# A change to a kernel

A Trainium2 kernel in raw Bass. Each change is traced through the code before it is run; then its result is given, and at the end why.

## The inputs

From the reference program:

~~~python
D_MODEL = 1024
BATCH = 1
SEQ = 1024
DEPTH = 2
GRID_W = 64
CTX_LEN = 256
RET_HEADS = 8
RET_DK = 64
RET_DV = 64
QK_WIDTH = RET_HEADS * RET_DK
RET_WIDTH = RET_HEADS * RET_DV
CONV_CH = 512
CONV_WIDTH = 31
MIX_WIDTH = RET_WIDTH + CONV_CH
D_FF = 4 * D_MODEL
CHUNK = 128
ROPE_BASE = 10000.0
LN_EPS = 1e-5
DEEPNORM_ALPHA = (2 * DEPTH) ** 0.25
DEEPNORM_BETA = (8 * DEPTH) ** -0.25
Q_OFF = 0
K_OFF = Q_OFF + QK_WIDTH
V_OFF = K_OFF + QK_WIDTH
G_OFF = V_OFF + RET_WIDTH
A_OFF = G_OFF + RET_WIDTH
B_OFF = A_OFF + CONV_CH
IN_WIDTH = B_OFF + CONV_CH
kernel_name = 'hybrid_retention_conformer_dit'
_drawn_inputs = setup_inputs
def setup_inputs(seed: int = 0) -> dict:
    key = jax.random.key(seed)
    ks = jax.random.split(key, 22)
    f32 = jnp.float32
    def nrm(k, shape, s):
        return jax.random.normal(k, shape, f32) * s
    base_rate = jnp.log(-jnp.log1p(-(2.0 ** (-5.0 - jnp.arange(RET_HEADS, dtype=f32)))))
    v_scale = jnp.ones((IN_WIDTH,), f32).at[V_OFF:G_OFF].set(DEEPNORM_BETA)
    return {
        'x': nrm(ks[0], (BATCH, SEQ, D_MODEL), 1.0),
        'c': nrm(ks[1], (BATCH, D_MODEL), 1.0),
        'ctx': nrm(ks[2], (BATCH, CTX_LEN, D_MODEL), 1.0),
        'c_ctx': nrm(ks[3], (D_MODEL,), 1.0),
        'w_ada': nrm(ks[4], (DEPTH, D_MODEL, 6 * D_MODEL), 0.5 * D_MODEL ** -0.5),
        'b_ada': nrm(ks[5], (DEPTH, 6 * D_MODEL), 0.01),
        'w_in': nrm(ks[6], (DEPTH, D_MODEL, IN_WIDTH), D_MODEL ** -0.5) * v_scale,
        'ret_log_rate_fwd': base_rate + nrm(ks[7], (DEPTH, RET_HEADS), 0.1),
        'ret_log_rate_bwd': base_rate + nrm(ks[8], (DEPTH, RET_HEADS), 0.1),
        'ret_gn_w': 1.0 + nrm(ks[9], (DEPTH, RET_WIDTH), 0.02),
        'ret_gn_b': nrm(ks[10], (DEPTH, RET_WIDTH), 0.02),
        'conv_w': nrm(ks[11], (DEPTH, CONV_WIDTH, CONV_CH), CONV_WIDTH ** -0.5),
        'conv_b': nrm(ks[12], (DEPTH, CONV_CH), 0.02),
        'conv_ln_w': 1.0 + nrm(ks[13], (DEPTH, CONV_CH), 0.02),
        'conv_ln_b': nrm(ks[14], (DEPTH, CONV_CH), 0.02),
        'w_out': nrm(ks[15], (DEPTH, MIX_WIDTH, D_MODEL), DEEPNORM_BETA * MIX_WIDTH ** -0.5),
        'ln1_w': 1.0 + nrm(ks[16], (DEPTH, D_MODEL), 0.02),
        'ln1_b': nrm(ks[17], (DEPTH, D_MODEL), 0.02),
        'w_ff1': nrm(ks[18], (DEPTH, D_MODEL, D_FF), D_MODEL ** -0.5),
        'w_ff2': nrm(ks[19], (DEPTH, D_FF, D_MODEL), DEEPNORM_BETA * D_FF ** -0.5),
        'ln2_w': 1.0 + nrm(ks[20], (DEPTH, D_MODEL), 0.02),
        'ln2_b': nrm(ks[21], (DEPTH, D_MODEL), 0.02),
    }
def setup_inputs(seed=0):
    import zlib
    import numpy as np
    out = dict(_drawn_inputs(seed))
    spreads = {}
    factors = {'b_ada': 6.312,
     'ret_log_rate_fwd': 22.648,
     'ret_log_rate_bwd': 22.712,
     'ret_gn_w': 41.925,
     'ret_gn_b': 41.938,
     'conv_b': 8.0,
     'conv_ln_w': 34.129,
     'conv_ln_b': 34.402}
    for name, (base, spread) in spreads.items():
        noise = np.random.default_rng([zlib.crc32(name.encode()), seed]).standard_normal(out[name].shape)
        drawn = base * np.exp(spread * noise) if base else spread * noise
        out[name] = jnp.asarray(drawn.astype(out[name].dtype))
    for name, factor in factors.items():
        out[name] = (out[name] * factor).astype(out[name].dtype)
    return out
~~~

## The kernel

This version passes the check below. Parts that the changes do not touch are left out, as marked.

~~~python
from contextlib import ExitStack
import numpy as np
import concourse.bass as bass
from concourse import mybir
from concourse.alu_op_type import AluOpType as ALU
F32 = mybir.dt.float32
F32R = mybir.dt.float32r
ACT = mybir.ActivationFunctionType
AX = mybir.AxisListType
P = 128
D = 1024
KT = D // P
DEPTH = 2
CTX_TILES, LAT_TILES = 2, 8
NT = CTX_TILES + LAT_TILES
NTOK = NT * P
HEADS, DK = 8, 64
PAIRS = HEADS // 2
CONV = 512
TAPS = 31
# ... lines 21 to 26 left out
K_SCALE = DK ** -0.5
UNIT = 1024
BLK = 256
NBLK = FF // BLK
RING = 6
IN_UNITS, OUT_UNITS = 24, 8
LAYER_UNITS = IN_UNITS + OUT_UNITS + 4 * NBLK
UT = REACH + CTX_TILES * P + 2 * REACH + LAT_TILES * P + REACH
def tiles_of(layer):
    return list(range(0 if layer < DEPTH - 1 else CTX_TILES, NT))
def chunks_of(layer):
    lat = [(CTX_TILES, 4), (CTX_TILES + 4, 4)]
    return ([(0, CTX_TILES)] if layer < DEPTH - 1 else []) + lat
# ... lines 40 to 46 stand in the diff
ADA_OWN = list(range(ADA_FIRST, 6))
ADA_PIECES_FIRST = ADA_FIRST * KT
ADA_PIECES_OWN = len(ADA_OWN) * KT
# ... lines 50 to 55 stand in the diff
    steps = []
# ... lines 57 to 72 stand in the diff
    finished, stored, pause, consumed, fetches = [], [], 3, False, [5]
    def load_units(count):
        for u, _ in loads[:count]:
            plan.append(("load", u))
# ... lines 77 to 82 left out
    while n < len(steps) or posts or len(valued) < PAIRS * len(tiles) or pieces or finished or stored:
# ... lines 84 to 106 left out
        else:
            late = n > len(steps) + 1
            following = [x for x in ready if x not in scored][:1]
            for x in following:
                plan.append(("scores", *x, late))
                scored.add(x)
            for p, t in now:
                plan.append(("values", p, t, late))
# ... lines 115 to 121 stand in the diff
                if t == run_order(layer, p)[-1]:
                    taps.append((p, 0))
            plan.append(("evac", evacs[0]))
# ... lines 125 to 144 stand in the diff
            ct, a = taps.pop(0)
            b = a
            while b < len(chain) and room > 0:
                room -= P * chunks_of(layer)[chain[b][1]][1] // 2
# ... lines 149 to 156 left out
        elif pieces:
# ... lines 158 to 161 left out
            if k == KT - 1:
                finished.append(s)
                pause = 2
        if n == 3:
            plan.append(("masks",))
# ... lines 167 to 172 stand in the diff
    dist = i[None, :] - i[:, None]
    cols = np.stack([-(i + 1), -(P - i), -(P - 1 - i), -i], axis=1)
    inv = np.power(f(10000.0), -(np.arange(DK // 4, dtype=f) / f(DK // 4))).astype(f)
# ... lines 176 to 180 left out
    rope = np.stack([np.concatenate([one, cos]), np.concatenate([0 * one, sin])], axis=1)
    rope = rope.reshape(NT, P, 2, DK // 2).transpose(1, 0, 2, 3)
    const = np.concatenate([np.eye(P, dtype=f), -np.maximum(dist, 0), -np.maximum(-dist, 0), cols], axis=1)
    return {"const_cols": np.ascontiguousarray(const, dtype=f),
            "const_rope": np.ascontiguousarray(rope, dtype=f)}
def layer_counts(l):
# ... lines 187 to 192 stand in the diff
        1: "kdec_done mask_arg mask_exp zero_set",
        2: "dec_op one_added",
# ... lines 195 to 198 left out
    }
    counts = {name: k for k, names in each.items() for name in names.split()}
# ... lines 201 to 211 stand in the diff
    for name in "h_done relu_done h_sq h_high h_split".split():
        counts[name] = hidden
    for name in "y_done y_gated y_read".split():
# ... lines 215 to 218 left out
def build(nc, x, c, ctx, c_ctx, w_ada, b_ada, w_in, rate_f, rate_b, gn_w, gn_b, conv_w, conv_b,
          cln_w, cln_b, w_out, ln1_w, ln1_b, w_ff1, w_ff2, ln2_w, ln2_b, const_cols, const_rope, out):
    es = ExitStack()
    with es:
# ... lines 223 to 229 left out
        g_d = nc.dram_tensor("gate_rows", (DEPTH, NTOK, 512), F32, kind="Internal").ap()
        cv_d = nc.dram_tensor("conv_columns", (DEPTH, 4, P, NTOK), F32, kind="Internal").ap()
        x_d = nc.dram_tensor("residual_rows", (LAT_TILES * P, D), F32, kind="Internal").ap()
# ... lines 233 to 236 left out
        x_hi, x_lo = x_hl[:, 0], x_hl[:, 1]
# ... lines 238 to 259 left out
        ident = keep(P)
# ... lines 261 to 280 left out
        X = work[:, XA:YA].rearrange("p (t d) -> p t d", d=D)
# ... lines 282 to 286 left out
        v_sb = m(NT, P)
        qk_t = m(NT, 2, P)
        rope = m(NT, 2, DK // 2)
        qk_raw = m(2, 2 * P)
        qk_rot = m(2, 2 * P)
        rot_tmp = m(2 * P)
        v_dec = m(2 * P)
        g_out = m(2, P)
# ... lines 295 to 307 left out
        rows = y(2, 512)
# ... lines 309 to 322 left out
        banks = [es.enter_context(nc.psum_tensor(f"bank{i}", [P, 512], F32)) for i in range(8)]
        ps_proj = banks[0:PROJ_BANKS]
        ps_tr, ps_u = banks[4][:, 0:2 * P], banks[4][:, 2 * P:]
# ... lines 326 to 341 left out
        S = {name: sem(name) for name in counts}
        S.update({name: [sem(f"{name}{i}") for i in range(2)] for name in pairs})
        def counted_before(l):
            base = {name: 0 for name in S}
            for before in range(l):
                for part in layer_counts(before):
                    for name, count in part.items():
                        base[name] += count
# ... lines 350 to 355 stand in the diff
            if u < IN_UNITS:
                kind, i = group = group_of_unit(u)
                if kind == "AB":
                    at = (5, 4)[u - UNIT_OF[group]] * 512 + i * P
                    return [(slice(0, UNIT), w_in[l, :, at:at + P].rearrange("(k p) n -> p k n", p=P))]
                parts = []
                for kk in range(2):
                    k = 2 * (u - UNIT_OF[group]) + kk
                    w = w_in[l, k * P:(k + 1) * P, :]
                    src = w[:, 0:4 * 512].rearrange("p (s c) -> p s c", s=4)[:, :, i * P:(i + 1) * P]
# ... lines 366 to 386 left out
        def slot(s, part):
            if s < 4:
                return (w_hi, w_lo)[part][:, s, :]
            return (h_hi, h_lo)[part][:, :, :].rearrange("p a b -> p (a b)")[:, (s - 4) * UNIT:(s - 3) * UNIT]
# ... lines 391 to 396 left out
        def unit_released(eng, l, u):
            s0 = BEFORE[l]
            if u < IN_UNITS:
                kind, i = group = group_of_unit(u)
                part = u - UNIT_OF[group]
# ... lines 402 to 408 stand in the diff
                if part < 3:
                    eng.wait_ge(w_used, 18 * l + 12 + 3 * g + part + 1)
                else:
                    eng.wait_ge(S["z_done"], s0["z_done"] + (g + 1) * len(tiles_of(l)))
# ... lines 413 to 443 left out
        def split_low(pool, l, u):
# ... lines 445 to 447 left out
            nc.gpsimd.tensor_tensor(slot(s, 1), raw[:, un % 2, :], slot(s, 0).bitcast(F32), ALU.subtract).then_inc(w_ready, 1)
        def three_passes(out_ps, hi, lo, whi, wlo, first, last):
# ... lines 450 to 456 stand in the diff
                if first_tile and k % 2 == 0:
# ... lines 458 to 465 stand in the diff
        def in_chunks(l, which):
            chunks = chunks_of(l)
# ... lines 468 to 510 left out
        def ln_source_ready(eng, l, which, t_last):
            if which:
                eng.wait_ge(S["ln1_done"], BEFORE[l]["ln1_done"] + tiles_of(l).index(t_last) + 1)
            elif l:
                eng.wait_ge(S["ln2_done"], BEFORE[l - 1]["ln2_done"] + tiles_of(l - 1).index(t_last) + 1)
            else:
                eng.wait_ge(x_in[[CTX_TILES - 1, CTX_TILES + 3, NT - 1].index(t_last)], 16)
        def conv_ranges(l):
            lat = 2 * REACH + CTX_TILES * P
            runs = [(CTX_TILES * P, 512, lat), (CTX_TILES * P + 512, 512, lat + 512)]
# ... lines 521 to 528 stand in the diff
        block = es.enter_context(nc.Block())
        @block.sync
        def _(sp):
            sp.dma_start(ident, const_cols[:, 0:P]).then_inc(const_in, 16)
# ... lines 533 to 570 left out
            for l in range(DEPTH):
# ... lines 572 to 583 left out
                sp.dma_start(dist, const_cols[:, P:3 * P].rearrange("p (a b) -> p a b", b=P)).then_inc(S["rope_in"], 16)
                sp.dma_start(rope, const_rope).then_inc(S["rope_in"], 16)
# ... lines 586 to 627 stand in the diff
                            sp.wait_ge(S["conv_op"], s0["conv_op"] + (ct + 1) * TAPS * R)
                            c0 = conv_ranges(l)[0][0]
                            sp.dma_start(cv_d[l, ct, :, c0:], acc[:, c0:]).then_inc(S["cv_st"], 16)
# ... lines 631 to 641 left out
                def residual(j):
# ... lines 643 to 646 left out
                    if l:
                        src = x_d[(t - CTX_TILES) * P:(t - CTX_TILES + 1) * P, :]
                    elif t < CTX_TILES:
                        src = ctx[0, t * P:(t + 1) * P, :]
                    else:
                        src = x[0, (t - CTX_TILES) * P:(t - CTX_TILES + 1) * P, :]
# ... lines 653 to 659 stand in the diff
                    if j == 4:
                        modulation(l, 1, S["mod2_in"])
                    sp.wait_ge(S["mix_a"], s0["mix_a"] + j - 1)
                    gates_of(j)
# ... lines 664 to 706 left out
        def _(pe):
# ... lines 708 to 717 left out
            def transpose_step(l, which, j):
# ... lines 719 to 725 left out
                for i in range(n):
                    mm = nc.tensor.transpose(tr_bank(which, j)[:, i * P:(i + 1) * P], X[:, t0 + i, k * P:(k + 1) * P], ident)
                mm.then_inc(S["tr_in"], 1)
            for l in range(DEPTH):
# ... lines 730 to 744 stand in the diff
                    s, cols = slot_of(l, u), slice(t0 * P, (t0 + nt) * P)
                    if t == run_order(l, p)[0]:
                        pe.wait_ge(w_ready, l * LAYER_UNITS + u + 1)
                    for k in range(KT):
                        if kind == "B" and p == 0:
                            pe.wait_ge(S["split_in"], s0["split_in"] + KT * t + k + 1)
                        wc, o = slice(k * P, (k + 1) * P), out_ps[:, 0:nt * P]
                        nc.tensor.matmul(o, slot(s, 0)[:, wc], x_hi[:, k, cols], start=k == 0, stop=False)
                        nc.tensor.matmul(o, slot(s, 0)[:, wc], x_lo[:, k, cols], start=False, stop=False)
                        mm = nc.tensor.matmul(o, slot(s, 1)[:, wc], x_hi[:, k, cols], start=False, stop=k == KT - 1)
# ... lines 755 to 764 left out
                for a in plan:
                    if a[0] == "proj":
                        i = a[1]
# ... lines 768 to 793 stand in the diff
                        pe.wait_ge(S["qd_done"], s0["qd_done"] + r + 1)
                        if late:
                            pe.wait_ge(S["evac_q"], s0["evac_q"] + n * PAIRS)
# ... lines 797 to 799 left out
                        nc.tensor.matmul(ps_scores(r, late), qk_t[:, t, 1, :], q_diag[:, r % 2, :], start=True, stop=True).then_inc(S["score_done"], 1)
                    elif a[0] == "values":
                        _, p, t, late = a
# ... lines 803 to 814 left out
                        nc.tensor.matmul(ps_o[:, P:3 * P], qk_t[:, t, 0, :], s_diag[:, r % 2, :], start=True, stop=True).then_inc(S["val_done"], 1)
                    elif a[0] == "ada":
                        _, s, k = a
# ... lines 818 to 824 left out
                for st in range(n + 3):
                    if st < n:
                        pe.wait_ge(S["cv_in"][st % 2], s0["cv_in"] + 16 * (st // 2 + 1))
                        if st >= 2:
# ... lines 829 to 835 stand in the diff
                            pe.wait_ge(S["conv_op"], s0["conv_op"] + 4 * TAPS * len(chunks))
                        for ct in range(4):
                            mm = nc.tensor.transpose(ps_c[st % 2][:, ct * P:(ct + 1) * P], cv_in[:, st % 2, ct, :], ident)
                        mm.then_inc(S["cvt_done"], 1)
                    j = st - 2
                    if 0 <= j < n:
# ... lines 842 to 845 left out
                        for k in range(KT):
                            mm = nc.tensor.transpose(ps_m[k // 4][:, (k % 4) * P:(k % 4 + 1) * P], X[:, T[j], k * P:(k + 1) * P], ident)
# ... lines 848 to 932 left out
        def _(act):
# ... lines 934 to 955 left out
            for l in range(DEPTH):
# ... lines 957 to 962 left out
                for j in range(N_IN0):
# ... lines 964 to 967 left out
                    if l and j in (4, 12):
# ... lines 969 to 975 stand in the diff
                        split_high(act, l, a[1], None)
                    elif a[0] == "ada_load":
                        _, s, k = a
# ... lines 979 to 999 left out
                    elif a[0] == "evac":
                        i = a[1]
                        kind, p, t = steps[i]
                        ps = ps_proj[i % PROJ_BANKS]
                        if kind == "A":
# ... lines 1005 to 1037 stand in the diff
                            r64 = slice(h * DK, (h + 1) * DK)
                            last = nc.scalar.activation(kv_u[r64, t, :, :], ps_u[r64, h * P:(h + 1) * P].rearrange("p (a b) -> p a b", b=DK), ACT.Copy)
                        last.then_inc(S["u_evac"], 1)
                    elif a[0] == "scores":
                        _, p, t, late = a
# ... lines 1043 to 1049 stand in the diff
                        last.then_inc(S["qd_done"], 1)
                    elif a[0] == "values":
                        _, p, t, late = a
                        r = row_of(l, p, t)
                        act.wait_ge(S["scan_op"], s0["scan_op"] + 2 * NT * (p + 1))
                        if r >= 2:
                            act.wait_ge(S["val_done"], s0["val_done"] + r - 1)
# ... lines 1057 to 1155 left out
        def _(pool):
# ... lines 1157 to 1160 left out
            for l in range(DEPTH):
# ... lines 1162 to 1165 left out
                pool.wait_ge(S["split_in"], s0["split_in"] + N_IN0)
                if l:
# ... lines 1168 to 1191 stand in the diff
                            pool.wait_ge(S["rot_done"], s0["rot_done"] + 2 * q)
                        for e in range(2):
                            nc.gpsimd.tensor_tensor(dst[:, :, :, e], src[:, :, :, e], cos, ALU.mult).then_inc(S["rot_part"], 1)
                            nc.gpsimd.tensor_tensor(tmp[:, :, :, e], src[:, :, :, 1 - e], sin, ALU.mult).then_inc(S["rot_part"], 1)
# ... lines 1196 to 1210 stand in the diff
                        o = X[:, T[j], 0:512]
                        if j == 0:
                            pool.wait_ge(S["rows_in"], s0["rows_in"] + 32)
                        pool.wait_ge(S["gn_norm"], s0["gn_norm"] + j + 1)
                        nc.gpsimd.tensor_tensor(o, o, rows[:, 0, :], ALU.mult).then_inc(S["gn_aff"], 1)
                        pool.wait_ge(S["gn_aff"], s0["gn_aff"] + 2 * j + 1)
                        nc.gpsimd.tensor_tensor(o, o, rows[:, 1, :], ALU.add).then_inc(S["gn_aff"], 1)
# ... lines 1218 to 1274 left out
        def _(dve):
# ... lines 1276 to 1280 left out
            def ada_bias(s):
                dve.wait_ge(ada_used, KT * (s + 1))
                dve.wait_ge(bias_in, 64 * max(s + 1, ADA_FIRST))
                for q in range(4):
                    row = ada_bias_rows(s, q)
                    last = nc.vector.tensor_tensor(row, ada_bank(s)[32 * q:32 * q + 2, 0:2 * P], row, ALU.add)
# ... lines 1287 to 1313 left out
            for l in range(DEPTH):
                s0, T = BEFORE[l], tiles_of(l)
                n = len(T)
                for s in range(0 if l else ADA_FIRST):
                    dve.wait_ge(mod_turned, s + 1)
                    turned = banks[s][:, 0:2 * P].rearrange("p (b q r) -> p b q r", b=2, r=32)[:, :, :, 0:2].rearrange("p b q c -> p c q b")
# ... lines 1320 to 1327 left out
                nc.vector.memset(u_t[:, :, 0:REACH], 0.0)
                mid = REACH + CTX_TILES * P
# ... lines 1330 to 1336 stand in the diff
                B_ORDER = [1, 0] + list(range(NT - 1, CTX_TILES - 1, -1))
                for a in plan:
                    if a[0] == "evac" and steps[a[1]][0] == "A":
                        i = a[1]
# ... lines 1341 to 1347 stand in the diff
                        nc.vector.tensor_tensor(u_t[:, ct % 2, at:at + nt * P], ps_proj[i % PROJ_BANKS][:, 0:nt * P], sig[:, 0:nt * P], ALU.mult).then_inc(S["glu_done"], 1)
                    elif a[0] == "ada_row":
                        ada_bias(a[1])
                    elif a[0] == "masks":
# ... lines 1352 to 1355 left out
                        for h in range(HEADS):
                            link(nc.vector.tensor_scalar(masks[:, h, :], dist[:, 1, :], decay[:, 1, h:h + 1], None, ALU.mult))
                            last = nc.vector.scalar_tensor_tensor(masks[:, h, :], dist[:, 0, :], decay[:, 0, h:h + 1], masks[:, h, :], ALU.mult, ALU.add)
# ... lines 1359 to 1383 left out
                    elif a[0] == "values":
# ... lines 1385 to 1395 left out
                        for h in range(2):
                            last = nc.vector.scalar_tensor_tensor(both[:, h, :], by_dir[:, h, 0, :], q_dec[:, 2 * p + h, 0:1], both[:, h, :], ALU.mult, ALU.add)
# ... lines 1398 to 1420 left out
                                nc.vector.tensor_scalar(acc_ps, taps_in, wcol, cb[:, ct:ct + 1], ALU.mult, ALU.add).then_inc(S["conv_op"], 1)
# ... lines 1422 to 1424 left out
                                nc.vector.scalar_tensor_tensor(into, taps_in, wcol, acc_ps, ALU.mult, ALU.add).then_inc(S["conv_op"], 1)
# ... lines 1426 to 1447 left out
                def low_part(j):
                    dve.wait_ge(S["mix_hi"], s0["mix_hi"] + j + 1)
                    cols = slice(T[j] * P, (T[j] + 1) * P)
                    for half in range(2):
                        last = nc.vector.tensor_tensor(x_lo[:, 4 * half:4 * half + 4, cols], banks[half][:, :].rearrange("p (a b) -> p a b", b=P),
# ... lines 1453 to 1583 left out
~~~

## The check

Each version is built for the chip and then run in the instruction-level simulator with its race detector on. The run must end, and the outputs must be finite and agree with the reference within bounds. A version can fail by a data race, a semaphore race, a deadlock, NaN or inf, wrong values, a read of memory that it has not written, or a refusal by the build. The simulator fills memory that was never written with NaN and refuses most reads of bytes that still belong to an earlier tile.

## Change 1, to the kernel above

~~~diff
--- before.py
+++ after.py
@@ -40,7 +40,8 @@
 def run_order(layer, i):
     runs = list(range(len(chunks_of(layer))))
     return runs[1:] + runs[:1] if layer == 0 and i else runs
-GROUPS = [("AB", 0), ("AB", 1), ("Q", 0), ("AB", 2), ("Q", 1), ("AB", 3), ("Q", 2), ("Q", 3)]
+GROUPS = [("AB", 0), ("AB", 1), ("Q", 0), ("AB", 2), ("Q", 1), ("Q", 2), ("AB", 3), ("Q", 3)]
+IN_HALVES = (3,)
 UNIT_OF = {group: sum(2 if kind == "AB" else 4 for kind, _ in GROUPS[:i]) for i, group in enumerate(GROUPS)}
 PROJ_BANKS = 3
 ADA_FIRST = 2
@@ -50,6 +51,8 @@
 def conv_chain(layer):
     lat = len(chunks_of(layer)) - 2
     return [(tap, r) for r in (*range(lat, lat + 2), *range(lat)) for tap in range(TAPS)]
+def last_kind(group):
+    return "G" if group[1] in IN_HALVES else "Q"
 def mix_in_plan(layer):
     tiles = tiles_of(layer)
     runs = len(chunks_of(layer))
@@ -57,16 +60,18 @@
     for kind, i in GROUPS:
         if kind == "AB":
             steps += [(half, i, r) for r in run_order(layer, i) for half in "BA"]
+        elif i in IN_HALVES:
+            steps += [("K", i, t) for t in range(NT)] + [("G", i, t) for t in tiles]
         else:
             steps += [(kind, i, t) for t in range(NT)]
     def last_step(u):
         group = max((g for g in GROUPS if UNIT_OF[g] <= u), key=UNIT_OF.get)
-        kind = group[0] if group[0] == "Q" else "BA"[u - UNIT_OF[group]]
+        kind = last_kind(group) if group[0] == "Q" else "BA"[u - UNIT_OF[group]]
         return max(n for n, st in enumerate(steps) if st[:2] == (kind, group[1]))
     loads = [(u, 0 if u < RING else last_step(u - RING)) for u in range(4, IN_UNITS + 4)]
     chain = conv_chain(layer)
     group_end = {last_step(UNIT_OF[g] + (1 if g[0] == "AB" else 3)) for g in GROUPS}
-    plan, evacs, posts, ready = [], list(range(len(steps))), [i for i, st in enumerate(steps) if st[0] == "Q"], []
+    plan, evacs, posts, ready = [], list(range(len(steps))), [i for i, st in enumerate(steps) if st[0] in "QKG"], []
     scored, valued, scanned, evac_at, taps = set(), set(), set(), {}, []
     n = 0
     pieces = [(s, k) for s in (() if layer else ADA_OWN) for k in range(KT)]
@@ -115,7 +120,7 @@
                 valued.add(ready.pop(0))
         while evacs and evacs[0] <= n:
             kind, p, t = steps[evacs[0]]
-            if kind == "Q" and p and t in tiles and (p - 1, t) not in valued:
+            if kind in "QK" and p and t in tiles and (p - 1, t) not in valued:
                 break
             if kind == "A":
                 assert all(ct > p - 2 for ct, _ in taps)
@@ -125,20 +130,22 @@
             evac_at[evacs.pop(0)] = n
         if n < len(steps):
             load_units(behind)
-        short = n < len(steps) and steps[n][0] != "Q" and chunks_of(layer)[steps[n][2]][1] < 4
+        short = n < len(steps) and steps[n][0] in "AB" and chunks_of(layer)[steps[n][2]][1] < 4
         k = 0
         while posts and k < 2 and evac_at.get(posts[0], n) < n - short:
             kind, p, t = steps[posts[0]]
             plan.append(("post", posts.pop(0)))
             k += 1
-            if t == NT - 1:
+            if t == NT - 1 and kind in "QK":
                 plan.append(("scan", p))
                 assert not p or all((p - 1, u) in valued for u in tiles)
-                ready += [(p, u) for u in tiles]
+                ready += [(p, u) for u in tiles if kind == "Q"]
+            if kind == "G":
+                ready.append((p, t))
         room = 6 * 2 * P
         if n + 1 < len(steps):
             kind, _, t = steps[n + 1]
-            room = 7 * 2 * P // (1 if t in tiles else 2) if kind == "Q" else 3 * P * chunks_of(layer)[t][1]
+            room = 7 * 2 * P // (1 if kind == "Q" and t in tiles else 2) if kind in "QKG" else 3 * P * chunks_of(layer)[t][1]
         if n < len(steps) and steps[n][0] == "A":
             room -= 2 * P
         while taps and room > 0:
@@ -167,6 +174,17 @@
         n += 1
     assert not taps and not loads
     return steps, plan
+def step_counts(layer, steps):
+    tiles = tiles_of(layer)
+    def before(counted):
+        return [sum(counted(*st) for st in steps[:i]) for i in range(len(steps) + 1)]
+    return {
+        "B": before(lambda kind, i, t: kind == "B"),
+        "A": before(lambda kind, i, t: kind == "A"),
+        "rope": before(lambda kind, i, t: kind in "QKG"),
+        "kv": before(lambda kind, i, t: kind in "QK"),
+        "gate": before(lambda kind, i, t: kind == "G" or kind == "Q" and t in tiles),
+        "turned": before(lambda kind, i, t: kind in "QKG" and t in tiles)}
 def shape_constants():
     f = np.float32
     i = np.arange(P, dtype=f)
@@ -187,6 +205,7 @@
     n = len(tiles_of(l))
     runs = len(chunks_of(l))
     conv_steps, q_tiles, ret_steps = 4 * runs, PAIRS * NT, PAIRS * n
+    roped, turned = q_tiles + len(IN_HALVES) * n, ret_steps + len(IN_HALVES) * n
     t_in, t_mlp = (1 + runs if l else runs) * KT, runs * KT
     hidden, shares = 2 * runs * NBLK, 2 * n * NBLK
     each = {
@@ -201,11 +220,11 @@
     counts.update(
         small_in=96 if l else 32, mod2_in=64, conv_in=112, rope_in=32, rows_in=32, grow_in=32, gate_in=64, gate2_in=32, ln2_in=32, cv_st=64,
         tr_in=t_in + t_mlp, hi_in=t_in + t_mlp, mod_in=t_in + t_mlp, split_in=t_in + t_mlp, gn_aff=2 * n,
-        proj_done=2 * conv_steps + q_tiles, post_evac=ret_steps,
+        proj_done=2 * conv_steps + roped, post_evac=turned, qk_ready=roped, post_done=roped,
         sig_done=conv_steps, glu_done=conv_steps, conv_op=4 * TAPS * runs, scan_op=2 * NT * PAIRS,
-        rot_part=4 * q_tiles, rot_done=2 * q_tiles,
+        rot_part=4 * roped, rot_done=2 * roped,
         z_done=2 * n, z_read=2 * n)
-    for name in "qk_ready v_ready vdec_done u_done u_evac".split():
+    for name in "v_ready vdec_done u_evac".split():
         counts[name] = q_tiles
     for name in "evac_q qd_done sd_done score_done prob_done val_done comb_a comb_b comb_done".split():
         counts[name] = ret_steps
@@ -350,6 +369,7 @@
             return base
         BEFORE = [counted_before(l) for l in range(DEPTH)]
         PLANS = [mix_in_plan(l) for l in range(DEPTH)]
+        COUNTS = [step_counts(l, PLANS[l][0]) for l in range(DEPTH)]
         def group_of_unit(u):
             return max((g for g in GROUPS if UNIT_OF[g] <= u), key=UNIT_OF.get)
         def unit_parts(l, u):
@@ -402,7 +422,7 @@
                 if kind == "Q" and part < 3:
                     eng.wait_ge(w_used, 18 * l + 3 * i + part + 1)
                 else:
-                    last_use = ("Q" if kind == "Q" else "BA"[part], i)
+                    last_use = (last_kind(group) if kind == "Q" else "BA"[part], i)
                     eng.wait_ge(S["proj_done"], s0["proj_done"] + 1 + max(n for n, st in enumerate(PLANS[l][0]) if st[:2] == last_use))
             else:
                 g, part = (u - IN_UNITS) // 4, u % 4
@@ -450,7 +470,7 @@
             nc.tensor.matmul(out_ps, hi, whi, start=first, stop=False)
             nc.tensor.matmul(out_ps, hi, wlo, start=False, stop=False)
             return nc.tensor.matmul(out_ps, lo, whi, start=False, stop=last)
-        def project(pe, l, u0, t, out_ps, first_tile, last_tile, done, part=slice(0, 512)):
+        def project(pe, l, u0, t, out_ps, first_tile, last_tile, done, part=slice(0, 512), outer=False):
             cols = slice(t * P, (t + 1) * P)
             for k in range(KT):
                 u = u0 + k // 2
@@ -458,8 +478,12 @@
                     pe.wait_ge(w_ready, l * LAYER_UNITS + u + 1)
                 wc = slice((k % 2) * 512 + part.start, (k % 2) * 512 + part.stop)
                 s = slot_of(l, u)
-                mm = three_passes(out_ps[:, part], x_hi[:, k, cols], x_lo[:, k, cols], slot(s, 0)[:, wc], slot(s, 1)[:, wc],
-                                  k == 0, k == KT - 1)
+                whi, wlo = (slot(s, half)[:, wc] for half in range(2))
+                out = out_ps[:, part]
+                if outer:
+                    whi, wlo = (w.rearrange("p (a b) -> p a b", b=P)[:, 0::3, :] for w in (whi, wlo))
+                    out = out_ps[:, 0:2 * P].rearrange("p (a b) -> p a b", b=P)
+                mm = three_passes(out, x_hi[:, k, cols], x_lo[:, k, cols], whi, wlo, k == 0, k == KT - 1)
                 if last_tile and k in (1, 3, 5):
                     mm.then_inc(w_used, 1)
             mm.then_inc(done, 1)
@@ -521,8 +545,6 @@
             return ([(0, CTX_TILES * P, 0)] if l < DEPTH - 1 else []) + runs
         def has_query(l, t):
             return t in tiles_of(l)
-        def queries_before(l, q):
-            return sum(has_query(l, i % NT) for i in range(q))
         def row_of(l, p, t):
             T = tiles_of(l)
             return p * len(T) + T.index(t)
@@ -586,42 +608,51 @@
                 if l == 0:
                     sp.wait_ge(mod_turned, ADA_FIRST)
                     ada_bias_load(ADA_FIRST)
-                def rows_of(j):
+                def o_rows_of(j):
                     t = T[j]
                     sp.dma_start(X[:, t, 0:512], o_d[l, t * P:(t + 1) * P, :]).then_inc(S["o_in"][j % 2], 16)
+                def cv_rows_of(j):
+                    t = T[j]
                     sp.dma_start(cv_in[:, j % 2, :, :], cv_d[l, :, :, t * P:(t + 1) * P].rearrange("c p n -> p c n")).then_inc(S["cv_in"][j % 2], 16)
                 def gates_of(j):
                     t = T[j]
                     sp.dma_start(g_in[:, j % 2, :], g_d[l, t * P:(t + 1) * P, :]).then_inc(S["g_in"][j % 2], 16)
                 steps, plan = PLANS[l]
-                q = 0
+                gate_at, roped = COUNTS[l]["gate"], COUNTS[l]["rope"][-1]
+                last_post = max(a[1] for a in plan if a[0] == "post")
+                last_taps = max(i for i, a in enumerate(plan) if a[0] == "taps")
+                first_rows = max(n * (PAIRS - 1) + 2, min(row_of(l, *a[1:3]) for a in plan[last_taps:] if a[0] == "values"))
                 R = len(conv_ranges(l))
                 for a in plan:
                     if a[0] == "fetch":
                         fetch_behind(sp, l, a[1])
-                    if a[0] == "evac" and steps[a[1]][0] == "Q":
+                    if a[0] == "evac" and gate_at[a[1] + 1] > gate_at[a[1]]:
                         _, p, t = steps[a[1]]
-                        if has_query(l, t):
-                            sp.wait_ge(S["evac_q"], s0["evac_q"] + queries_before(l, q) + 1)
-                            sp.dma_start(g_d[l, t * P:(t + 1) * P, p * P:(p + 1) * P], g_out[:, q % 2, :]).then_inc(S["g_st"][q % 2], 16)
-                        q += 1
+                        g = gate_at[a[1]]
+                        sp.wait_ge(S["evac_q"], s0["evac_q"] + g + 1)
+                        sp.dma_start(g_d[l, t * P:(t + 1) * P, p * P:(p + 1) * P], g_out[:, g % 2, :]).then_inc(S["g_st"][g % 2], 16)
                     if a[0] == "values":
                         _, p, t, late = a
                         r = row_of(l, p, t)
                         sp.wait_ge(S["comb_done"], s0["comb_done"] + r + 1)
                         sp.dma_start(o_d[l, t * P:(t + 1) * P, p * P:(p + 1) * P], o_out[:, r % 2, :]).then_inc(S["o_st"][r % 2], 16)
-                        if r == n * (PAIRS - 1) + 2:
-                            sp.wait_ge(S["conv_op"], s0["conv_op"] + 4 * TAPS * R)
-                            sp.wait_ge(S["cv_st"], s0["cv_st"] + 64)
-                            sp.wait_ge(S["scan_op"], s0["scan_op"] + 2 * NT * PAIRS)
-                            sp.wait_ge(S["u_done"], s0["u_done"] + NT * PAIRS)
-                            for par in range(2):
-                                sp.wait_ge(S["g_st"][par], s0["g_st"] + 16 * (n * PAIRS // 2))
-                        if r - n * (PAIRS - 1) in (2, 3):
-                            sp.wait_ge(S["o_st"][r % 2], s0["o_st"] + 16 * (r // 2))
-                            rows_of(r % 2)
-                            gates_of(r % 2)
-                            sp.dma_start(rows[:, r % 2, :], (gn_w, gn_b)[r % 2][l].partition_broadcast(P)).then_inc(S["rows_in"], 16)
+                        if r in (first_rows, first_rows + 1):
+                            j = r - first_rows
+                            if j == 0:
+                                sp.wait_ge(S["conv_op"], s0["conv_op"] + 4 * TAPS * R)
+                                sp.wait_ge(S["cv_st"], s0["cv_st"] + 64)
+                            sp.wait_ge(S["o_st"][j], s0["o_st"] + 16 * (n * (PAIRS - 1) // 2 + 1))
+                            o_rows_of(j)
+                    if a == ("post", last_post):
+                        sp.wait_ge(S["post_done"], s0["post_done"] + roped)
+                        sp.wait_ge(S["conv_op"], s0["conv_op"] + 4 * TAPS * R)
+                        sp.wait_ge(S["cv_st"], s0["cv_st"] + 64)
+                        for par in range(2):
+                            sp.wait_ge(S["g_st"][par], s0["g_st"] + 16 * (n * PAIRS // 2))
+                        for j in range(2):
+                            cv_rows_of(j)
+                            gates_of(j)
+                            sp.dma_start(rows[:, j, :], (gn_w, gn_b)[j][l].partition_broadcast(P)).then_inc(S["rows_in"], 16)
                     if a[0] == "taps":
                         _, ct, a0, a1 = a
                         if a1 == TAPS * R:
@@ -653,7 +684,8 @@
                     sp.dma_start(X[:, t, :], src).then_inc(S["res_in"][j % 2], 16)
                 for j in range(2, n):
                     sp.wait_ge(S["cvt_done"], s0["cvt_done"] + j - 1)
-                    rows_of(j)
+                    o_rows_of(j)
+                    cv_rows_of(j)
                     if j == 2:
                         for cd in range(2):
                             sp.dma_start(gate_row[:, cd, :], ada_d[l, cd, 2 * D:2 * D + 512].partition_broadcast(P)).then_inc(S["grow_in"], 16)
@@ -730,15 +762,15 @@
                 s0, T = BEFORE[l], tiles_of(l)
                 n = len(T)
                 steps, plan = PLANS[l]
-                qn, bs, as_ = ([sum(st[0] == kind for st in steps[:i]) for i in range(len(steps) + 1)] for kind in "QBA")
+                counted = COUNTS[l]
                 def project_step(i):
                     kind, p, t = steps[i]
                     out_ps = ps_proj[i % PROJ_BANKS]
-                    if kind == "Q":
+                    if kind in "QKG":
                         if (p, t) == (0, 0):
                             pe.wait_ge(S["split_in"], s0["split_in"] + N_IN0)
-                        project(pe, l, UNIT_OF["Q", p], t, out_ps[:, :], t == 0, t == NT - 1, S["proj_done"],
-                                slice(0, 512) if has_query(l, t) else slice(P, 3 * P))
+                        project(pe, l, UNIT_OF["Q", p], t, out_ps[:, :], kind != "G" and t == 0, kind != "K" and t == NT - 1, S["proj_done"],
+                                slice(P, 3 * P) if kind == "K" or not has_query(l, t) else slice(0, 512), kind == "G")
                         return
                     u = UNIT_OF["AB", p] + "BA".index(kind)
                     t0, nt = chunks_of(l)[t]
@@ -768,26 +800,31 @@
                         if i < PROJ_BANKS:
                             continue
                         j = i - PROJ_BANKS
-                        if steps[j][0] == "Q" and has_query(l, steps[j][2]):
-                            pe.wait_ge(S["evac_q"], s0["evac_q"] + queries_before(l, qn[j + 1]))
-                        elif steps[j][0] == "Q":
-                            pe.wait_ge(S["v_ready"], s0["v_ready"] + qn[j + 1])
+                        if steps[j][0] == "G" or steps[j][0] == "Q" and has_query(l, steps[j][2]):
+                            pe.wait_ge(S["evac_q"], s0["evac_q"] + counted["gate"][j + 1])
+                        elif steps[j][0] in "QK":
+                            pe.wait_ge(S["v_ready"], s0["v_ready"] + counted["kv"][j + 1])
                         elif steps[j][0] == "B":
-                            pe.wait_ge(S["sig_done"], s0["sig_done"] + bs[j + 1])
+                            pe.wait_ge(S["sig_done"], s0["sig_done"] + counted["B"][j + 1])
                         else:
-                            pe.wait_ge(S["glu_done"], s0["glu_done"] + as_[j + 1])
+                            pe.wait_ge(S["glu_done"], s0["glu_done"] + counted["A"][j + 1])
                         project_step(i)
                     elif a[0] == "post":
-                        q = qn[a[1]]
-                        pe.wait_ge(S["rot_done"], s0["rot_done"] + 2 * (q + 1))
-                        pe.wait_ge(S["vdec_done"], s0["vdec_done"] + q + 1)
-                        if q:
-                            pe.wait_ge(S["u_evac"], s0["u_evac"] + q)
-                        src = qk_rot[:, q % 2, :]
-                        if has_query(l, steps[a[1]][2]):
-                            for h in range(2):
-                                nc.tensor.transpose(ps_tr[:, h * P:(h + 1) * P], src[:, h * P:(h + 1) * P], ident)
-                        nc.tensor.matmul(ps_u[:, 0:2 * P], src[:, P:2 * P], v_dec, start=True, stop=True).then_inc(S["u_done"], 1)
+                        kind, _, t = steps[a[1]]
+                        rope_at, kv_at, turned_at = (counted[name][a[1]] for name in ("rope", "kv", "turned"))
+                        pe.wait_ge(S["rot_done"], s0["rot_done"] + 2 * (rope_at + 1))
+                        if kv_at:
+                            pe.wait_ge(S["u_evac"], s0["u_evac"] + kv_at)
+                        if turned_at:
+                            pe.wait_ge(S["post_evac"], s0["post_evac"] + turned_at)
+                        src = qk_rot[:, rope_at % 2, :]
+                        if has_query(l, t):
+                            for h in {"Q": (0, 1), "K": (1,), "G": (0,)}[kind]:
+                                mm = nc.tensor.transpose(ps_tr[:, h * P:(h + 1) * P], src[:, h * P:(h + 1) * P], ident)
+                        if kind != "G":
+                            pe.wait_ge(S["vdec_done"], s0["vdec_done"] + kv_at + 1)
+                            mm = nc.tensor.matmul(ps_u[:, 0:2 * P], src[:, P:2 * P], v_dec, start=True, stop=True)
+                        mm.then_inc(S["post_done"], 1)
                     elif a[0] == "scores":
                         _, p, t, late = a
                         r = row_of(l, p, t)
@@ -829,7 +866,7 @@
                             pe.wait_ge(S["cnorm"], s0["cnorm"] + st - 1)
                         elif st == 0:
                             pe.wait_ge(S["evac_q"], s0["evac_q"] + n * PAIRS)
-                            pe.wait_ge(S["post_evac"], s0["post_evac"] + n * PAIRS)
+                            pe.wait_ge(S["post_evac"], s0["post_evac"] + counted["turned"][-1])
                             pe.wait_ge(S["u_evac"], s0["u_evac"] + NT * PAIRS)
                             pe.wait_ge(S["prob_done"], s0["prob_done"] + n * PAIRS)
                             pe.wait_ge(S["comb_done"], s0["comb_done"] + n * PAIRS)
@@ -969,7 +1006,7 @@
                         load(l, 2 + (j > 4))
                     modulate_step(l, 0, j)
                 steps, plan = PLANS[l]
-                qn, bs, as_ = ([sum(st[0] == kind for st in steps[:i]) for i in range(len(steps) + 1)] for kind in "QBA")
+                counted = COUNTS[l]
                 R = len(conv_ranges(l))
                 for a in plan:
                     if a[0] == "load":
@@ -1005,33 +1042,36 @@
                             continue
                         act.wait_ge(S["proj_done"], s0["proj_done"] + i + 1)
                         if kind == "B":
-                            if bs[i]:
-                                act.wait_ge(S["glu_done"], s0["glu_done"] + bs[i])
+                            if counted["B"][i]:
+                                act.wait_ge(S["glu_done"], s0["glu_done"] + counted["B"][i])
                             w = chunks_of(l)[t][1] * P
                             nc.scalar.activation(sig[:, 0:w], ps[:, 0:w], ACT.Sigmoid).then_inc(S["sig_done"], 1)
                         else:
-                            q = qn[i]
-                            if q >= 2:
-                                act.wait_ge(S["rot_done"], s0["rot_done"] + 2 * (q - 1))
-                            own = slice(0 if has_query(l, t) else P, 2 * P)
-                            nc.scalar.activation(qk_raw[:, q % 2, own], ps[:, own], ACT.Copy).then_inc(S["qk_ready"], 1)
-                            if p:
-                                act.wait_ge(S["vdec_done"], s0["vdec_done"] + q - NT + 1)
-                                if t in T:
-                                    act.wait_ge(S["val_done"], s0["val_done"] + row_of(l, p - 1, t) + 1)
-                            nc.scalar.activation(v_sb[:, t, :], ps[:, 2 * P:3 * P], ACT.Copy).then_inc(S["v_ready"], 1)
-                            if has_query(l, t):
-                                stored = queries_before(l, q)
-                                if stored >= 2:
-                                    act.wait_ge(S["g_st"][q % 2], s0["g_st"] + 16 * (stored // 2))
-                                nc.scalar.activation(g_out[:, q % 2, :], ps[:, 3 * P:4 * P], ACT.Copy).then_inc(S["evac_q"], 1)
+                            rope_at, kv_at, g = (counted[name][i] for name in ("rope", "kv", "gate"))
+                            if rope_at >= 2:
+                                act.wait_ge(S["rot_done"], s0["rot_done"] + 2 * (rope_at - 1))
+                            own = slice(P if kind == "K" or not has_query(l, t) else 0, P if kind == "G" else 2 * P)
+                            nc.scalar.activation(qk_raw[:, rope_at % 2, own], ps[:, own], ACT.Copy).then_inc(S["qk_ready"], 1)
+                            if kind != "G":
+                                if p:
+                                    act.wait_ge(S["vdec_done"], s0["vdec_done"] + kv_at - NT + 1)
+                                    if t in T:
+                                        act.wait_ge(S["val_done"], s0["val_done"] + row_of(l, p - 1, t) + 1)
+                                nc.scalar.activation(v_sb[:, t, :], ps[:, 2 * P:3 * P], ACT.Copy).then_inc(S["v_ready"], 1)
+                            if kind != "K" and has_query(l, t):
+                                if g >= 2:
+                                    act.wait_ge(S["g_st"][g % 2], s0["g_st"] + 16 * (g // 2))
+                                gate = ps[:, P:2 * P] if kind == "G" else ps[:, 3 * P:4 * P]
+                                nc.scalar.activation(g_out[:, g % 2, :], gate, ACT.Copy).then_inc(S["evac_q"], 1)
                     elif a[0] == "post":
                         i = a[1]
                         kind, p, t = steps[i]
-                        q = qn[i]
-                        act.wait_ge(S["u_done"], s0["u_done"] + q + 1)
+                        act.wait_ge(S["post_done"], s0["post_done"] + counted["rope"][i] + 1)
                         if has_query(l, t):
-                            nc.scalar.activation(qk_t[:, t, :, :], ps_tr.rearrange("p (a b) -> p a b", b=P), ACT.Copy).then_inc(S["post_evac"], 1)
+                            own = {"Q": slice(0, 2), "K": slice(1, 2), "G": slice(0, 1)}[kind]
+                            nc.scalar.activation(qk_t[:, t, own, :], ps_tr.rearrange("p (a b) -> p a b", b=P)[:, own, :], ACT.Copy).then_inc(S["post_evac"], 1)
+                        if kind == "G":
+                            continue
                         if p:
                             act.wait_ge(S["scan_op"], s0["scan_op"] + 2 * NT * p)
                         for h in range(2):
@@ -1043,7 +1083,8 @@
                         r = row_of(l, p, t)
                         if r >= 2:
                             act.wait_ge(S["score_done"], s0["score_done"] + r - 1)
-                        act.wait_ge(S["post_evac"], s0["post_evac"] + r + 1)
+                        own_post = max(i for i, st in enumerate(steps) if st[0] in "QG" and st[1:] == (p, t))
+                        act.wait_ge(S["post_evac"], s0["post_evac"] + counted["turned"][own_post + 1])
                         for h in range(2):
                             r64 = slice(h * DK, (h + 1) * DK)
                             last = nc.scalar.activation(q_diag[r64, r % 2, h * P:(h + 1) * P], qk_t[r64, t, 0, :], ACT.Copy)
@@ -1168,24 +1209,25 @@
                     pool.wait_ge(x_st, 32)
                 nc.gpsimd.memset(diag_both, 0.0).then_inc(S["zero_set"], 1)
                 steps, plan = PLANS[l]
-                q = 0
+                counted = COUNTS[l]
                 for a in plan:
                     if a[0] == "load":
                         split_low(pool, l, a[1])
-                    elif a[0] == "evac" and steps[a[1]][0] == "Q":
-                        _, p, t = steps[a[1]]
+                    elif a[0] == "evac" and steps[a[1]][0] in "QKG":
+                        kind, p, t = steps[a[1]]
+                        q, kv_at = counted["rope"][a[1]], counted["kv"][a[1]]
                         if q == 0:
                             pool.wait_ge(S["rope_in"], s0["rope_in"] + 32)
                             pool.wait_ge(S["kdec_done"], s0["kdec_done"] + 1)
                         pool.wait_ge(S["qk_ready"], s0["qk_ready"] + q + 1)
                         if q >= 2:
-                            pool.wait_ge(S["u_done"], s0["u_done"] + q - 1)
+                            pool.wait_ge(S["post_done"], s0["post_done"] + q - 1)
                         src = qk_raw[:, q % 2, :].rearrange("p (h f e) -> p h f e", h=4, e=2)
                         dst = qk_rot[:, q % 2, :].rearrange("p (h f e) -> p h f e", h=4, e=2)
                         tmp = rot_tmp.rearrange("p (h f e) -> p h f e", h=4, e=2)
-                        if not has_query(l, t):
-                            src, dst, tmp = (piece[:, 2:] for piece in (src, dst, tmp))
-                        half = [P, 4 if has_query(l, t) else 2, DK // 2]
+                        heads = slice(2 if kind == "K" or not has_query(l, t) else 0, 2 if kind == "G" else 4)
+                        src, dst, tmp = (piece[:, heads] for piece in (src, dst, tmp))
+                        half = [P, heads.stop - heads.start, DK // 2]
                         cos = rope[:, t, 0, :].unsqueeze(1).to_broadcast(half)
                         sin = rope[:, t, 1, :].unsqueeze(1).to_broadcast(half)
                         if q:
@@ -1196,15 +1238,17 @@
                         pool.wait_ge(S["rot_part"], s0["rot_part"] + 4 * (q + 1))
                         nc.gpsimd.tensor_tensor(dst[:, :, :, 0], dst[:, :, :, 0], tmp[:, :, :, 0], ALU.subtract).then_inc(S["rot_done"], 1)
                         nc.gpsimd.tensor_tensor(dst[:, :, :, 1], dst[:, :, :, 1], tmp[:, :, :, 1], ALU.add).then_inc(S["rot_done"], 1)
-                        pool.wait_ge(S["v_ready"], s0["v_ready"] + q + 1)
-                        if q:
-                            pool.wait_ge(S["u_done"], s0["u_done"] + q)
+                        if kind == "G":
+                            continue
+                        pool.wait_ge(S["v_ready"], s0["v_ready"] + kv_at + 1)
+                        if kv_at:
+                            before = max(i for i in range(a[1]) if steps[i][0] in "QK")
+                            pool.wait_ge(S["post_done"], s0["post_done"] + counted["rope"][before] + 1)
                         kd = k_dec_raw if (l == DEPTH - 1 and t < CTX_TILES) else k_dec
                         by_head = [P, 2, 2, DK]
                         nc.gpsimd.tensor_tensor(v_dec.rearrange("p (h d e) -> p h d e", h=2, d=2),
                                                 v_sb[:, t, :].rearrange("p (h e) -> p h e", h=2).unsqueeze(2).to_broadcast(by_head),
                                                 kd[:, 2 * p:2 * p + 2, :].unsqueeze(3).to_broadcast(by_head), ALU.mult).then_inc(S["vdec_done"], 1)
-                        q += 1
                 for st in range(n + 1):
                     j = st - 1
                     if j >= 0:
@@ -1330,7 +1374,7 @@
                 nc.vector.memset(u_t[:, :, mid:mid + 2 * REACH], 0.0)
                 link(nc.vector.memset(u_t[:, :, UT - REACH:UT], 0.0))
                 steps, plan = PLANS[l]
-                qn, bs, as_ = ([sum(st[0] == kind for st in steps[:i]) for i in range(len(steps) + 1)] for kind in "QBA")
+                counted = COUNTS[l]
                 runs = conv_ranges(l)
                 R = len(runs)
                 F_ORDER = list(range(NT))
@@ -1341,7 +1385,7 @@
                         _, ct, r = steps[i]
                         t0, nt = chunks_of(l)[r]
                         dve.wait_ge(S["proj_done"], s0["proj_done"] + i + 1)
-                        dve.wait_ge(S["sig_done"], s0["sig_done"] + as_[i] + 1)
+                        dve.wait_ge(S["sig_done"], s0["sig_done"] + counted["A"][i] + 1)
                         if ct >= 2:
                             dve.wait_ge(S["conv_op"], s0["conv_op"] + (ct - 1) * TAPS * R)
                         at = REACH + t0 * P + (2 * REACH if t0 >= CTX_TILES else 0)
~~~

### Trace

1. Hunks in order.
- GROUPS moves ("Q",2) before ("AB",3); IN_HALVES = (3,); `last_kind`.
- `mix_in_plan`: pair 3 becomes NT "K" steps, then n "G" steps; evac, post, ready and room rules change.
- `step_counts`: prefix counts B, A, rope, kv, gate, turned.
- `layer_counts`: `post_done` replaces `u_done`; roped and turned totals.
- `unit_released`: last use is ("G",3).
- `project(outer=True)`: weight blocks 0 and 3 into bank columns 0:256.
- sync: `o_rows_of`, `cv_rows_of` and `gates_of` are split, placed at `first_rows` and at ("post", last_post).
- PE: bank waits and post. ACT: evac, post and scores. Pool: rotation and v_dec. DVE: only the count name.

2. Units and ring. The new numbers are AB0 0-1, AB1 2-3, Q0 4-7, AB2 8-9, Q1 10-13, Q2 14-17, AB3 18-19, Q3 20-23. `w_used` still counts 3 per Q group in the order 0,1,2,3. Pair 3 increments only where `kind != "K" and t == NT - 1`, which is G tile 9, so the total stays 12 and `3 * i + part + 1` holds. Part 3 waits for `proj_done` of the last G. K tile 0 waits `w_ready`; G follows on the same PE queue. Unit 24 replaces unit 18, free during K; unit 26 replaces unit 20, free only from within the last G, which `last_step` returns. Exact load positions rest on lines 77-106, left out.

3. Operands of the G matmul. `[:, 0::3, :]` of [128,4,128] gives blocks 0 and 3, q and g. The output is [128,2,128] in columns 0:256 of one bank. ACT copies q with `own` = 0:P and the gate from `ps[:, P:2 * P]`. K writes P:3P; ACT reads k at P:2P and v at 2P:3P. Start is at k == 0 only, one group per bank. Shapes agree.

4. Totals. Layer 0 (n=10): rope 30+10+10 = 50, kv 40, gate 40, turned 50. Layer 1 (n=8): rope 30+10+8 = 48, kv 40, gate 32, turned 24+8+8 = 40. `roped` = 40+n gives 50 and 48; `turned` = 4n+n gives 50 and 40. `vdec_done`, `v_ready` and `u_evac` remain 40. `evac_q` is 4n. All match.

5. Can qk_rot be overwritten early? Pool at rope index q waits `post_done >= q - 1`, which is post q-2, the last reader of parity q%2. ACT writes qk_raw[q%2] after `rot_done >= 2(q-1)`. rot_tmp waits 2q. v_dec is rewritten after `post_done` reaches `rope[before] + 1`, its previous reader. Closed.

6. Bank 4 holds ps_tr and ps_u. A PE post waits `u_evac >= kv_at` and `post_evac >= turned_at`. For the first G post kv_at = 40, so K's last ps_u read is done; for the second G, turned_at includes the first G's copy. For a query-less K tile in layer 1, u_evac covers it. No PE write meets an ACT read.

7. Does qk_t lose live data? K evac on ACT waits `val_done` of row (2,t) before v_sb, and both K and G posts for t come later on ACT. Scores of (3,t) wait for `turned[own_post + 1]`, with own_post the G step. K was posted before it. PE then follows `qd_done`. Closed.

8. Gate stores. g_out[g%2] waits 16*(g//2), exactly the earlier stores of that parity; the total per parity is 16*(2n), as `n * PAIRS // 2` says. Each store of parity g%2 is issued only after the ACT write that waited for its predecessor, so no two in flight share the semaphore, which the Trainium skill's DMA page warns about.

9. Can sync deadlock on `cv_st >= 64` at ("post", last_post)? The fourth store is issued by sync itself at the last taps entry, so that entry must come earlier. Layer 0 has 74 steps: A3 ends at 53, K 54-63, G 64-73. The last post is at n=74 at the earliest (`evac_at < n`). ct 2 is finished near n=42. ct 3 has 62 taps of 256 and 31 of 128. n=53: room 896-256 = 640, 3 taps. n=54-67: 4 each, 59 in total. n=68: 3 wide and 1 narrow. n=69-72: 7 each, leaving 2. n=73: done. If A3 is evacuated one iteration late, it also ends at 73. So it precedes the post by one iteration.

10. Layer 1 has 64 steps: A3 ends at 45, K 46-55, G 56-63. At n=45, 3 taps; then 4 each for 59, ending at 60. The last post is at 64. Closed too. The A3 assertion needs ct 0 and 1 done, and they finish before Q2.

11. `first_rows`. In layer 0 the last taps are at n=73; G tile 8 is ready at 73 and tile 9 at 74, so their values come after. The smallest row after is at most 38, and `first_rows + 1` at most 39, the last row. Both X loads are therefore issued. In layer 1, row 26 or shortly after. The wait is `16 * (n * 3 // 2 + 1)` = 256 for n=10: parity j rows up to 3n+j number 16, so row 30+j is included. Later stores on the same semaphore start only after comb_done of rows whose writer reused o_out; that DVE wait is at lines left out.

12. Removed waits: `scan_op` and `u_done` at the X load. comb_done of a pair 3 row follows val_done, whose s_diag came from ACT after `scan_op >= 2 * NT * (p + 1)`. That implies the full scan. u_done is not implied for late G posts, so X tiles T[0], T[1] columns 0:512 must not share bytes with qk_raw or qk_rot. Lines 262-307 partly left out decide; v_sb and qk_t were already live then. cv_in, g_in and rows wait for the full `post_done`, which covers qk_raw, qk_rot, rot_tmp and v_dec, and for g_st, which covers g_out. Sync has by then passed comb_done of several pair 3 rows, so the scan is covered as well.

13. Can the last_post wait block its own producers? The final posts need rot_done, u_evac and g_st from earlier entries; the taps need values and taps entries already stored. No cycle appears.

14. Weighing. No printed line gives a fault. The riskiest new access is the early X load against late G rotation buffers, closed only as far as the printed `conv_op`, `cv_st` and comb_done waits reach; next is the one-iteration margin of step 9, closed by the count there. A stale `u_done` in an omitted line cannot be seen. The forecast is a pass.

Verdict before the run: it passes the check (chance of passing: 77 in 100).

### Result

The version passed the check. It also gave the right result on a Trainium2 chip.

## Why change 1 passed

A near version deadlocked:

~~~text
DeadlockException: Deadlock detected!
simulate(): machine quiescent with 7 timeline(s) still parked — deadlock:
  Core 0: PE waits for ACT, ACT waits for SP, SP waits for DVE, DVE waits for PE.
  The program has branches, so an instruction said to be still to come may never run.
  Core 0: PE is stuck at I-3775 (EventSemaphore, just before kernel.py:850): sd_done (Sem199) is 35 and must be >= 36. ACT I-11141 (Activation, kernel.py:1099) would add 1, but comes 4 instructions after I-11135, where ACT is stuck; 36 more instructions would add to it.
[cut]
~~~

From that version to this one:

~~~diff
--- before.py
+++ after.py
@@ -32,5 +32,4 @@
 IN_UNITS, OUT_UNITS = 24, 8
 LAYER_UNITS = IN_UNITS + OUT_UNITS + 4 * NBLK
-FIRST_ROWS = 2
 UT = REACH + CTX_TILES * P + 2 * REACH + LAT_TILES * P + REACH
 def tiles_of(layer):
@@ -622,4 +621,6 @@
                 gate_at, roped = COUNTS[l]["gate"], COUNTS[l]["rope"][-1]
                 last_post = max(a[1] for a in plan if a[0] == "post")
+                last_taps = max(i for i, a in enumerate(plan) if a[0] == "taps")
+                first_rows = max(n * (PAIRS - 1) + 2, min(row_of(l, *a[1:3]) for a in plan[last_taps:] if a[0] == "values"))
                 R = len(conv_ranges(l))
                 for a in plan:
@@ -636,6 +637,6 @@
                         sp.wait_ge(S["comb_done"], s0["comb_done"] + r + 1)
                         sp.dma_start(o_d[l, t * P:(t + 1) * P, p * P:(p + 1) * P], o_out[:, r % 2, :]).then_inc(S["o_st"][r % 2], 16)
-                        if r - n * (PAIRS - 1) in (FIRST_ROWS, FIRST_ROWS + 1):
-                            j = r - n * (PAIRS - 1) - FIRST_ROWS
+                        if r in (first_rows, first_rows + 1):
+                            j = r - first_rows
                             if j == 0:
                                 sp.wait_ge(S["conv_op"], s0["conv_op"] + 4 * TAPS * R)
~~~

The easiest place to break is the early load of the o rows on the sync queue. Before it, that queue waits for `S["conv_op"]` at `4 * TAPS * R` and for `cv_st` at 64. The taps and the fourth column store must come earlier in the plan, because sync issues that store itself at the last taps entry.

The near version put the wait at row `n * (PAIRS - 1) + 2`, which is 32 in layer 0. G tiles of pair 3 become ready one by one while taps still run, up to n = 73 of 74 steps. Parked there, sync issues no later gate store. The message closes the ring: SP waits for DVE, DVE for PE, PE for ACT, ACT for SP. PE needs `sd_done` 36, which is row 35 in layer 0. ACT is stuck four instructions before that increment, likely on a `g_st` wait whose store sync has not issued. That pairing is not named.

`first_rows` takes the larger of the old row and the smallest values row found in `plan[last_taps:]`, so every taps entry precedes the wait. The post block is safe as well: the last taps come at n = 73, the last post at 74.

The rule comes from the code and the message: an in-order queue must not wait for work that needs that queue's own later entries.

The trace in hindsight. Step 9 decided most: 3 taps at n = 53, 4 each for n = 54-67, 3 wide and 1 narrow at 68, 28 at 69-72, and the last 2 at 73, so the wait at the last post follows the last taps. That recounts, as do the 64 steps of layer 1 in step 10.

Step 11 placed `first_rows` after the last taps and tested that both X loads are issued. It never named the ring through later gate stores, which is the real risk; step 13's "No cycle appears" covers only the last post. Steps 2, 11 and 12 leaned on left-out lines. The pass settles step 12's X overlap and step 11's reuse of o_out for these runs.

To carry over. When tiles become ready earlier and interleave with other work, check that every blocking wait on an in-order DMA-issuing queue comes after all of that queue's own stores that the awaited work needs, directly or through other engines.
